# A change to a kernel

A Trainium2 kernel in raw Bass. Each change is traced through the code before it is run; then its result is given, and at the end why.

## The inputs

From the reference program:

~~~python
D_MODEL = 1024
BATCH = 1
SEQ = 1024
DEPTH = 1
RET_HEADS = 4
RET_DK = 128
RET_DV = 256
RET_CHUNK = 128
NSA_HEADS = 8
NSA_KV_GROUPS = 2
NSA_GROUP_HEADS = NSA_HEADS // NSA_KV_GROUPS
NSA_DK = 64
CMP_BLOCK = 32
CMP_STRIDE = 16
CMP_HIDDEN = 256
SEL_BLOCK = 64
SEL_TOPK = 8
WINDOW = 512
D_FF = 2816
CONV_W = 3
EPS = 1e-6
NEG = -1e30
FORCE = 1e9
IN_SIZES = (RET_HEADS * RET_DK, RET_HEADS * RET_DK, RET_HEADS * RET_DV, RET_HEADS * RET_DV,
            NSA_HEADS * NSA_DK,
            NSA_KV_GROUPS * NSA_DK, NSA_KV_GROUPS * NSA_DK, NSA_KV_GROUPS * NSA_DK,
            NSA_KV_GROUPS * NSA_DK, NSA_KV_GROUPS * NSA_DK, NSA_KV_GROUPS * NSA_DK,
            3 * NSA_HEADS, D_MODEL, D_MODEL)
N_IN = sum(IN_SIZES)
_first_inputs = first_inputs
_narrow_inputs = first_inputs
D_MIX = D_MODEL
D_RWKV = D_MIX // 2
D_S5 = D_MIX - D_RWKV
RWKV_HEAD = 64
N_RWKV_HEADS = D_RWKV // RWKV_HEAD
LORA_W = 64
LORA_A = 64
LORA_G = 128
S5_CH = 16
S5_STATE = 64
def setup_inputs(seed=0):
    out = dict(first_inputs(seed))
    for name, value in second_inputs(seed + 1).items():
        if name != "x":
            out[name + "_2"] = value
    return out
def setup_inputs(seed=0):
    import zlib
    import numpy as np
    out = dict(_drawn_inputs(seed))
    spreads = {}
    factors = {'cmp_b1_v': 3.581,
     'b_ada_2': 8.0,
     'rw_w2_2': 8.0,
     'rw_a0_2': 8.0,
     'rw_a2_2': 4.957,
     'rw_k_k_2': 23.07,
     'rw_k_a_2': 7.902,
     'rw_lnx_w_2': 32.166,
     'rw_lnx_b_2': 200.0,
     's5_a_re_2': 64.0,
     's5_a_im_2': 64.0,
     's5_log_dt_2': 64.0,
     's5_b_re_2': 64.0,
     's5_b_im_2': 64.0,
     's5_c_re_2': 64.0,
     's5_c_im_2': 64.0,
     's5_b_glu_2': 28.746,
     's5_gain_2': 24.631}
    for name, (base, spread) in spreads.items():
        noise = np.random.default_rng([zlib.crc32(name.encode()), seed]).standard_normal(out[name].shape)
        drawn = base * np.exp(spread * noise) if base else spread * noise
        out[name] = __import__('jax').numpy.asarray(drawn.astype(out[name].dtype))
    for name, factor in factors.items():
        out[name] = (out[name] * factor).astype(out[name].dtype)
    return out
~~~

## The kernel

This version passes the check below. Parts that the changes do not touch are left out, as marked.

~~~python
from contextlib import ExitStack, contextmanager
import numpy as np
import concourse.bass as bass
from concourse import mybir
P = 128
F32 = mybir.dt.float32
F32R = mybir.dt.float32r
ACT = mybir.ActivationFunctionType
ALU = mybir.AluOpType
AX = mybir.AxisListType.X
S = 1024
D = 1024
KD = D // P
NT = S // P
HALF = 512
NH = S // HALF
# ... lines 17 to 23 left out
RET_H, RET_DK, RET_DV = 4, 128, 256
NSA_H, NSA_G, NSA_D = 8, 2, 64
# ... lines 26 to 28 left out
N_KROWS = N_BLK + 2
WINDOW = 512
# ... lines 31 to 35 left out
GP = S5_G // 2
STEP = 8
NCK = S // STEP
KB = 1024
ARENA = 17 * KB
NORM_AT = 176
# ... lines 42 to 44 left out
    def at(self, name, kib, shape, dtype=F32):
        return self.nc.alloc_sbuf_tensor_at(name, shape, dtype, offset=ARENA + int(kib * KB))
@contextmanager
def phase(nc, names, banks=()):
    with ExitStack() as ctx:
        sems = {n: nc.alloc_semaphore(name=f"{n}_{nc.next_id()}") for n in names.split()}
        psum = {n: ctx.enter_context(nc.psum_tensor(f"{n}_{nc.next_id()}", shape, dt)) for n, shape, dt in banks}
# ... lines 52 to 58 left out
    def do(self, ins):
        self.n += 1
        ins.then_inc(self.sem, 1)
        return ins
# ... lines 63 to 78 left out
def pairs(eng, n, body, between=None):
    def both_parities(p):
        for b in range(2):
            body(p, b)
# ... lines 83 to 108 stand in the diff
                tiles, view = (KD, then) if u == n_units else (k_tiles, weight(u))
                sp.dma_start(raw[b][:, 0:tiles, :], view).then_inc(s[f"weight_loaded{b}"], 16)
        @block.gpsimd
        def _(pool):
# ... lines 113 to 119 stand in the diff
                pool.wait_ge(s[f"hi_done{b}"], nth(u))
                nc.gpsimd.tensor_tensor(w_lo[b][:, 0:tiles, :], raw[b][:, 0:tiles, :], w_hi[b][:, 0:tiles, :],
                                        ALU.subtract).then_inc(s[f"split_done{b}"], 1)
                if norm and u == norm.pool_unit:
                    norm.pool_part(pool)
        @block.tensor
        def _(pe):
            for u in range(n_units):
                b = u % 2
                if u >= ready_units:
# ... lines 130 to 135 stand in the diff
def pool_high(nc, out, x, one):
    return nc.gpsimd.tensor_tensor(out, x, one.unsqueeze(2).broadcast_to(x.shape), ALU.mult)
def three_pass(nc, acc, w_hi, w_lo, hi, lo, k_tiles, w_cols=slice(0, P), ready=None):
    last = None
# ... lines 140 to 142 left out
        last = tile_products(nc, acc, w_hi, w_lo, hi, lo, k, k_tiles, w_cols)
    return last
def tile_products(nc, acc, w_hi, w_lo, hi, lo, k, k_tiles, w_cols=slice(0, P), halves=NH):
    for i, (w, x) in enumerate(((w_hi, hi), (w_hi, lo), (w_lo, hi))):
        for t in range(halves):
            last = nc.tensor.matmul(acc[:, t, :], w[:, k, w_cols], x[:, k, t * HALF:(t + 1) * HALF],
                                    start=(k == 0 and i == 0), stop=(k == k_tiles - 1 and i == 2))
    return last
# ... lines 151 to 154 left out
PRM = {}
# ... lines 156 to 159 left out
    PRM[_name] = _row
    _row += _n
ADA = 256
PRM_ROWS = 2
PRM_COLS = ADA + 48 + 80
# ... lines 165 to 172 left out
        self.nc, self.env, self.ins = nc, env, ins
# ... lines 174 to 192 left out
        nc, env, stats = self.nc, self.env, self.stats
# ... lines 194 to 219 left out
        nc, env, stats = self.nc, self.env, self.stats
# ... lines 221 to 246 left out
            nc.vector.tensor_tensor(env["lo"][:, :, c], self.mid[i % 2][:], env["hi"][:, :, c], ALU.subtract).then_inc(s["lo_done"], 1)
# ... lines 248 to 262 left out
        nc.vector.tensor_copy(env["prm"][:, 0:PRM_ROWS * P], rows_ps.rearrange("p r c -> p (r c)")).then_inc(s["prm_done"], 1)
# ... lines 264 to 292 left out
def rms_programs(nc, mem, env, block, s, tot, name, at, tails, act_middle=None, ready_sums=None):
    xT, ones, ident = env["xT"], env["ones"], env["ident"]
    sq = [mem.at(f"{name}_sq{b}", at + 4 * b, [P, S]) for b in range(2)]
    sums = ready_sums or mem.at(f"{name}_sums", at + 8, [P, S])
# ... lines 297 to 302 left out
    def _(act):
        for k in range(0 if ready_sums else KD):
            b = k % 2
            if k >= 2:
                act.wait_ge(s["summed"], k - 1)
            nc.scalar.activation(sq[b][:], xT[:, k, :], ACT.Square).then_inc(s[f"squared{b}"], 1)
        act.wait_ge(s["norm_step"], 2)
        nc.scalar.activation(compact[:], compact[:], ACT.Sqrt).then_inc(s["root_done"], 1)
        act.wait_ge(s["root_turned"], 1)
        nc.scalar.activation(row[:], tot[0:NT, 1, 0:P], ACT.Copy).then_inc(s["row_done"], 1)
        if act_middle:
            act_middle(act)
        if act_tail:
            act_tail(act)
    @block.vector
    def _(dve):
        for k in range(0 if ready_sums else KD):
            dve.wait_ge(s[f"squared{k % 2}"], k // 2 + 1)
            if k == 0:
                nc.vector.tensor_copy(sums[:], sq[0][:]).then_inc(s["summed"], 1)
            else:
                dve.wait_ge(s["summed"], k)
                nc.vector.tensor_tensor(sums[:], sums[:], sq[k % 2][:], ALU.add).then_inc(s["summed"], 1)
        dve.wait_ge(s["total"], 1)
        steps = Steps(dve, s["norm_step"])
        steps.link(nc.vector.tensor_scalar(compact[:], tot[:, 0, 0:NT], 1.0 / D, EPS, ALU.mult, ALU.add))
        steps.do(nc.vector.reciprocal(compact[:], compact[:]))
        dve.wait_ge(s["rstd_done"], 1)
        dve_tail(dve)
# ... lines 332 to 349 left out
    def __init__(self, nc, mem, env, name, gain=None, scale=None, shift=None, sums=None):
        self.nc, self.mem, self.env, self.name, self.gain, self.scale, self.shift = nc, mem, env, name, gain, scale, shift
        self.sums = sums
    def programs(self, block, s, tot, at, act_middle=None):
        nc, prm, xT, gain, scale, shift = self.nc, self.env["prm"], self.env["xT"], self.gain, self.scale, self.shift
        hi = self.env["hi"]
# ... lines 356 to 380 left out
        nc, hi, lo = self.nc, self.env["hi"], self.env["lo"]
# ... lines 382 to 385 left out
        nc, hi, lo = self.nc, self.env["hi"], self.env["lo"]
        for k in range(1, KD):
            pool.wait_ge(self.s["hi_done"], k + 1)
            nc.gpsimd.tensor_tensor(lo[:, k, :], self.mid[k % 2][:], hi[:, k, :], ALU.subtract).then_inc(self.s["lo_done"], 1)
# ... lines 390 to 396 left out
        nc, prm, xT, hi = self.nc, self.env["prm"], self.env["xT"], self.env["hi"]
        ones, ident = self.env["ones"], self.env["ident"]
        gain, scale, shift, name = self.gain, self.scale, self.shift, self.name
# ... lines 400 to 403 left out
        first, second = compact[:, 0:NT], compact[:, NT:2 * NT]
# ... lines 405 to 421 left out
        def _(act):
            act.wait_ge(s["norm_step"], 7)
            nc.scalar.activation(compact[:], compact[:], ACT.Sqrt).then_inc(s["root_done"], 1)
            act.wait_ge(s["root_turned"], 1)
            nc.scalar.activation(row[:], tot[0:2 * NT, 1, 0:P], ACT.Copy).then_inc(s["row_done"], 1)
            act.wait_ge(s["ada_ready"], 2)
            for k in range(KD):
                act.wait_ge(s["mid_done"], k + 1)
                nc.scalar.activation(mid[k % 2][:], mid[k % 2][:], ACT.Identity, bias=prm[:, shift + k:shift + k + 1],
                                     scale=prm[:, scale + k:scale + k + 1]).then_inc(s["modulated"], 1)
                act.wait_ge(s["modulated"], k + 1)
                nc.scalar.activation(hi[:, k, :], mid[k % 2][:], ACT.Copy).then_inc(s["hi_done"], 1)
# ... lines 434 to 460 left out
def norm_out(nc, mem, env, name, gain, out, sums):
    xT, prm, ident, ones = env["xT"], env["prm"], env["ident"], env["ones"]
# ... lines 463 to 466 left out
    TURNS = 3
    banks = [("tot", [P, HALF], F32)] + [(f"turn{b}", [P, KD, P], F32) for b in range(TURNS)]
    with phase(nc, "gains_ready total norm_step root_done stored turned0 turned1 turned2 read0 read1 read2 ", banks) as (block, s, ps):
        tot = ps["tot"]
        @block.tensor
        def _(pe):
            for i in range(NT):
                last = nc.tensor.matmul(tot[:, i:i + 1], sums[:, i * P:(i + 1) * P], ones[:, 0:1], start=True, stop=True)
            last.then_inc(s["total"], 1)
            pe.wait_ge(s["gains_ready"], KD)
            for i in range(NT):
                b = i % TURNS
                if i >= TURNS:
                    pe.wait_ge(s[f"read{b}"], i // TURNS)
                for k in range(KD):
                    last = nc.tensor.matmul(ps[f"turn{b}"][:, k, :], xT[:, k, i * P:(i + 1) * P], diag[k][:], start=True, stop=True)
                last.then_inc(s[f"turned{b}"], 1)
        @block.vector
        def _(dve):
            for k in range(KD):
                nc.vector.tensor_scalar(diag[k][:], ident[:], prm[:, gain + k:gain + k + 1], None, ALU.mult).then_inc(s["gains_ready"], 1)
            steps = Steps(dve, s["norm_step"])
            dve.wait_ge(s["total"], 1)
            steps.link(nc.vector.tensor_scalar(compact[:], tot[:, 0:NT], 1.0 / D, EPS, ALU.mult, ALU.add))
            steps.do(nc.vector.reciprocal(compact[:], compact[:]))
            dve.wait_ge(s["root_done"], 1)
            for i in range(1, NT, 2):
                b = i % TURNS
                dve.wait_ge(s[f"turned{b}"], i // TURNS + 1)
                nc.vector.tensor_scalar(rows[i][:].rearrange("p (k f) -> p k f", k=KD), ps[f"turn{b}"][:], compact[:, i:i + 1], None,
                                        ALU.mult).then_inc(s[f"read{b}"], 1)
        @block.scalar
        def _(act):
            act.wait_ge(s["norm_step"], 2)
            nc.scalar.activation(compact[:], compact[:], ACT.Sqrt).then_inc(s["root_done"], 1)
            act.wait_ge(s["root_done"], 1)
            for i in range(0, NT, 2):
                b = i % TURNS
                act.wait_ge(s[f"turned{b}"], i // TURNS + 1)
                nc.scalar.activation(rows[i][:].rearrange("p (k f) -> p k f", k=KD), ps[f"turn{b}"][:], ACT.Copy,
                                     scale=compact[:, i:i + 1]).then_inc(s[f"read{b}"], 1)
        @block.sync
        def _(sp):
            for i in range(NT):
# ... lines 511 to 517 stand in the diff
        @block.scalar
        def _(act):
            for u in range(KD):
                act.wait_ge(s[f"acc_read{u % 2}"], u // 2 + 1)
                if u > 0:
                    act.wait_ge(s["sum_done"], u)
                nc.scalar.activation(sq[:], xT[:, u, :], ACT.Square).then_inc(s["square_done"], 1)
        @block.vector
        def _(dve):
# ... lines 527 to 537 left out
            def add_square(u):
                dve.wait_ge(s["square_done"], u + 1)
                if u == 0:
                    nc.vector.tensor_copy(sums[:], sq[:]).then_inc(s["sum_done"], 1)
                else:
                    dve.wait_ge(s["sum_done"], u)
                    nc.vector.tensor_tensor(sums[:], sums[:], sq[:], ALU.add).then_inc(s["sum_done"], 1)
            for u in range(KD):
# ... lines 546 to 552 stand in the diff
ADA_W = 2 * P
def feed_forward(nc, mem, env, name, up, down, kind, norm, sums, gate=None, w_ada=None):
    xT, prm, hi, lo = env["xT"], env["prm"], env["hi"], env["lo"]
    C = FT // 2
    at = 104
    raw = [mem.at(f"{name}_raw{b}", at + 4 * b, [P, KD, P]) for b in range(2)]
    w_hi = [mem.at(f"{name}_whi{b}", at + 8 + 4 * b, [P, KD, P], F32R) for b in range(2)]
    w_lo = [mem.at(f"{name}_wlo{b}", at + 16 + 4 * b, [P, KD, P], F32R) for b in range(2)]
# ... lines 561 to 578 left out
    banks = [(n, [P, NH, HALF], F32) for n in ("up0", "up1", "dn0", "dn1")]
    with phase(nc, names, banks) as (block, s, ps):
        acc = [ps["up0"], ps["up1"]]
# ... lines 582 to 646 left out
        def _(pool):
            def split_up(c, j):
                for i in range(2):
                    pool.wait_ge(s[f"up_done{i}"], 2 * c + j)
                    pool.wait_ge(s[f"up_hi{i}"], 2 * c + j + 1)
                    nc.gpsimd.tensor_tensor(w_lo[i][:], raw[i][:], w_hi[i][:], ALU.subtract).then_inc(s[f"up_split{i}"], 1)
            def split_down(d):
                pool.wait_ge(s["chunk_done"], d)
                pool.wait_ge(s["down_hi"], d + 1)
                nc.gpsimd.tensor_tensor(d_lo[:], d_raw[:], d_hi[:], ALU.subtract).then_inc(s["down_split"], 1)
            turns(pool, split_up, split_down, norm.pool_part)
# ... lines 658 to 871 left out
def projections_and_retention(nc, mem, env, w_in, projT, Y, s5d, N_, selT, ocmp, then, ins):
    prm, ident, hi, lo = env["prm"], env["ident"], env["hi"], env["lo"]
    N = len(PROJ_UNITS)
# ... lines 875 to 879 left out
    at = 104
    raw, w_hi, w_lo = mem.weights
# ... lines 882 to 892 left out
    col = mem.at("ret_col", 205, [P, 2 * RET_H])
# ... lines 894 to 934 left out
    before = mem.at("cmp_before", 196, [P, N_BLK, N_BLK])
# ... lines 936 to 953 left out
    banks = [("acc0", [P, NH, HALF], F32), ("acc1", [P, NH, HALF], F32), ("tot", [P, NH, HALF], F32), ("turn", [P, HALF], F32), ("s5", [P, HALF], F32)]
    with phase(nc, names, banks) as (block, s, ps):
        acc = [ps["acc0"], ps["acc1"]]
# ... lines 957 to 1820 left out
        self.nc, self.x, self.hi, self.lo = nc, x, hi, lo
    def programs(self, block, s, tot, at):
        nc, x, hi, lo = self.nc, self.x, self.hi, self.lo
        self.s = s
        @block.scalar
        def _(act):
            for k in range(KD):
                nc.scalar.activation(hi[:, k, :], x(k), ACT.Copy).then_inc(s["hi_done"], 1)
        @block.vector
        def _(dve):
            for k in range(KD):
                dve.wait_ge(s["hi_done"], k + 1)
                nc.vector.tensor_tensor(lo[:, k, :], x(k), hi[:, k, :], ALU.subtract).then_inc(s["lo_done"], 1)
# ... lines 1834 to 1842 left out
    low, blk = slice(0, NSA_D), slice(NSA_D, NSA_D + N_KROWS)
# ... lines 1844 to 1848 left out
    SEMS = "keys_in keys_high keys_rest edges_in query_in query_step query_split "
# ... lines 1850 to 1852 left out
        self.N, self.projT, self.selT, self.ins = N, projT, selT, ins
        self.one = mem.one
        self.raw = [mem.at(f"nsa_kraw{j}", 168 + 8 * j, [P, NSA_G, S]) for j in range(2)]
    def programs(self, block, s, tot, at):
        super().programs(block, s, tot, at)
        nc, N, raw, projT, ins = self.nc, self.N, self.raw, self.projT, self.ins
        rows = NSA_D + N_KROWS
        low = slice(0, NSA_D)
        @block.gpsimd
        def _(pool):
            for j, t in enumerate((KS, KW)):
                k = projT[t * P:(t + 1) * P, :].rearrange("(g d) t -> d g t", d=NSA_D)
                pool.dma_start(raw[j][low], k).then_inc(s["keys_in"], 16)
                pool.dma_start(raw[j][NSA_D:rows], ins[("k_krows", "k_wrows")[j]]).then_inc(s["keys_in"], 16)
            load_queries(nc, pool, N["qh"][0], projT, self.selT, ins, 0, s["query_in"])
            pool.dma_start(N["edges"][:], ins["k_edges"]).then_inc(s["edges_in"], 16)
            pool.dma_start(N["eye"][:], ins["k_ident"]).then_inc(s["edges_in"], 16)
            pool.wait_ge(s["edges_in"], 32)
        @block.scalar
        def _(act):
            act.wait_ge(s["lo_done"], KD)
            for j, (both_parts, blk) in enumerate(((N["ks_both"], N["ks_blk"]), (N["kw_both"], N["kw_blk"]))):
                act.wait_ge(s["keys_in"], 64)
                nc.scalar.activation(both_parts[low], raw[j][low], ACT.Copy).then_inc(s["keys_high"], 1)
                nc.scalar.activation(blk[0:rows], raw[j][0:rows], ACT.Copy).then_inc(s["keys_rest"], 1)
        @block.vector
        def _(dve):
            for j, both_parts in enumerate((N["ks_both"], N["kw_both"])):
                dve.wait_ge(s["keys_high"], j + 1)
                nc.vector.tensor_tensor(both_parts[NSA_D:P], raw[j][low], both_parts[low], ALU.subtract).then_inc(s["keys_rest"], 1)
# ... lines 1883 to 1904 left out
def nsa_attend(nc, mem, env, N, projT, selT, ocmp, then, ins):
    ident, hi, lo = env["ident"], env["hi"], env["lo"]
# ... lines 1907 to 1910 left out
    raw, w_hi, w_lo = (x[0][:, 0:4, :] for x in mem.weights)
    names = both("q_in q_split scores_done max_done exp_done inverted scaled grouped group_copied o_done o_read") + "o_in0 o_in1 o_in2 o_in3 o_in4 o_in5 o_in6 o_in7 vector_step pool_step weight_loaded weight_high weight_split"
    banks = [(f"sc{r}", [P, S], F32) for r in range(2)] + [(f"{n}{r}", [P, HALF], F32) for n in ("pt", "ob") for r in range(2)]
    JOBS = [(h, i, r) for h in range(NSA_H) for i in range(NT) for r in range(2)]
    NJ, PER_HEAD = len(JOBS), 2 * NT
    first = lambda i, r: 0 if r == 0 else max(0, i - WINDOW // P)
    tiles = lambda i, r: i + 1 - first(i, r)
    GROUPS, before = [], []
# ... lines 1919 to 1922 left out
    NG = len(GROUPS)
# ... lines 1924 to 1928 left out
        def _(sp):
            sp.dma_start(raw, then).then_inc(s["weight_loaded"], 16)
            for h in range(1, NSA_H):
                p, b = divmod(h, 2)
                before_it = p - 1 + b
                if before_it > 0:
                    sp.wait_ge(s[f"q_split{b}"], before_it)
                load_queries(nc, sp, qh[b], projT, selT, ins, h, s[f"q_in{b}"])
                if h == 1:
                    for i in range(NT):
                        sp.dma_start(N["o"][:, i, :], ocmp[:, i, :]).then_inc(s[f"o_in{i}"], 16)
# ... lines 1940 to 1952 left out
            nc.gpsimd.tensor_tensor(w_lo, raw, w_hi, ALU.subtract).then_inc(s["weight_split"], 1)
# ... lines 1954 to 2079 left out
def gated_epilogue(nc, mem, name, gate, store=None, other=None, split=None):
# ... lines 2081 to 2083 left out
    st = [mem.at(f"{name}_stage{b}", (128 if store is not None else 92) + 4 * b, [P, S]) for b in range(2)]
    halves = lambda x: x.rearrange("p (h t) -> p h t", h=NH)
    def epilogue(block, s, acc, ps):
# ... lines 2087 to 2104 left out
        def _(dve):
            def body(p, b):
# ... lines 2107 to 2112 left out
                if store is None:
# ... lines 2114 to 2121 left out
                    nc.vector.tensor_tensor(tile(m_lo), st[b][:], tile(m_hi), ALU.subtract).then_inc(s["vector_step"], 1)
                    dve.wait_ge(s["vector_step"], u + 1)
            pairs(dve, KD, body)
    return epilogue
L = 64
RWKV_TILES = 4
# ... lines 2128 to 2133 stand in the diff
        lora=mem.at("rw_lora", 202.5, [P, S]),
        glo=mem.at("rw_glo", 36, [P, S]),
        wa2=mem.at("rw_wa2", 197, [P, HALF]),
        g2=mem.at("rw_g2", 199, [P, HALF]),
# ... lines 2138 to 2146 left out
    sp.dma_start(rw["g2"][:], ins["rw_g2_2"].rearrange("a k n -> (a k) n")).then_inc(sem, 16)
    for name in ("masks", "eye2", "pick", "blockmeans", "blockones"):
        sp.dma_start(rw[name][:], ins[f"k_{name}"]).then_inc(sem, 16)
def rwkv_bank_uses():
    at, count = {}, {b: 0 for b in RWKV_BANKS}
    def use(banks, *key):
        for b in banks.split():
            at[(b, *key)] = count[b]
            count[b] += 1
# ... lines 2156 to 2161 left out
    T = RWKV_TILES
# ... lines 2163 to 2215 left out
    for c in range(9, 15):
        use("X0", "scan", T - 1, c)
    use("W0 W1", "y", T - 1)
    use("W0 W1", "mean", T - 1)
# ... lines 2220 to 2228 stand in the diff
    GT, H, ST, eyew = (mem.at(f"rw_{n}", 4 * i, [P, 16, L]) for i, n in enumerate(("GT", "H", "ST", "eyew")))
    rh = mem.at("rw_rh", 16, [P, S])
    Y = [mem.at(f"rw_y{b}", 20 + 4 * b, [P, S]) for b in range(2)]
# ... lines 2232 to 2240 left out
    bonus = [big(f"bonus{b}", 160 + 4 * b) for b in range(3)]
    X0 = [mem.at(f"rw_X{g}", 172 + 2 * g, [P, 2, 2, 2, L]) for g in range(4)]
# ... lines 2243 to 2246 left out
    gate_w, gate_b = (mem.at(f"rw_gate_{n}", 128 + 4 * i, [P, S]) for i, n in enumerate("wb"))
    blockmeans, blockones, glo, lora, wa2, g2, eye2, pick, masks = (rw[n] for n in "blockmeans blockones glo lora wa2 g2 eye2 pick masks".split())
    neg_k, one_less = (mem.at(f"rw_{n}", 201.5 + 0.125 * i, [P, 4]) for i, n in enumerate(("neg_k", "one_less")))
    k16, v16 = (mem.at(f"rw_{n}", 201.75 + 0.125 * i, [P, 16]) for i, n in enumerate(("k16", "v16")))
    krow, vrow = (mem.at(f"rw_{n}", (196.5, 202)[i], [16, P]) for i, n in enumerate(("krow", "vrow")))
    col = lambda name, f: prm[:, PRM[name] + f:PRM[name] + f + 1]
# ... lines 2253 to 2266 stand in the diff
        def written(eng, b, *key):
            eng.wait_ge(s[f"written_{b}"], at[(b, *key)] + 1)
        def taken(eng, b, *key):
            eng.wait_ge(s[f"read_{b}"], at[(b, *key)] + 1)
        @block.sync
        def _(sp):
            c = s["const_in"]
            for f in range(T):
# ... lines 2275 to 2279 left out
                sp.dma_start(k[:], zT[(f + ZK) * P:(f + ZK + 1) * P, :]).then_inc(s["key_in"], 16)
# ... lines 2281 to 2283 left out
                for dst, t in ((R[f % 2], ZR), (v, ZV)):
                    sp.dma_start(dst[:], zT[(f + t) * P:(f + t + 1) * P, :]).then_inc(s["z_in"], 16)
# ... lines 2286 to 2294 stand in the diff
            def half_products(name, f, w, x):
                for t in range(NH):
                    free(pe, f"W{t}", name, f)
                    nc.tensor.matmul(W[:, t, :], w, x[:, halves[t]], start=True, stop=True).then_inc(s[f"written_W{t}"], 1)
# ... lines 2299 to 2316 left out
            def spread(name, f, x):
# ... lines 2318 to 2490 left out
            def deviations(f):
                taken(pe, "X1", "var_row", f)
                spread("spread", f, vrow)
# ... lines 2494 to 2501 stand in the diff
                        scan(f - 1, n + 1)
                    if f + 1 < T:
# ... lines 2504 to 2581 left out
                if f > 0:
                    gates(f - 1)
            for c in range(9, 15):
# ... lines 2585 to 2597 stand in the diff
                for t in range(NH):
                    written(act, f"W{t}", "decay", f)
                    nc.scalar.activation(sig[:, halves[t]], W[:, t, :], ACT.Sigmoid, bias=col("rw_w0_2", f)).then_inc(s[f"read_W{t}"], 1)
            def rate(f):
                for t in range(NH):
                    written(act, f"W{t}", "rate", f)
                    nc.scalar.activation(a[:, halves[t]], W[:, t, :], ACT.Sigmoid, bias=col("rw_a0_2", f)).then_inc(s[f"read_W{t}"], 1)
# ... lines 2605 to 2659 left out
            def affine(f):
                for t in range(NH):
# ... lines 2662 to 2669 stand in the diff
                nc.scalar.activation(tile_of(hi, f), Y[f % 2][:], ACT.Copy).then_inc(s["high"], 1)
            def between(f, n2, i):
# ... lines 2672 to 2707 left out
            for f in range(T):
# ... lines 2709 to 2724 left out
                inverse(f, 1)
                solved(f, 1)
# ... lines 2727 to 2732 stand in the diff
            weighed_gate(T - 1, 1)
            row("var_row", T - 1, vrow)
            for t in range(NH):
                act.wait_ge(s["y_last"], t + 1)
                nc.scalar.activation(hi[:, T - 1, halves[t]], Y[(T - 1) % 2][:, halves[t]], ACT.Copy).then_inc(s["high"], 1)
        @block.gpsimd
        def _(pool):
# ... lines 2740 to 2774 left out
            def low(f):
                pool.wait_ge(s["high"], f + 1)
                nc.gpsimd.tensor_tensor(tile_of(lo, f), Y[f % 2][:], tile_of(hi, f), ALU.subtract).then_inc(s["low"], 1)
# ... lines 2778 to 2780 left out
            for f in range(T):
# ... lines 2782 to 2784 left out
                if f > 1:
                    low(f - 2)
                if f + 1 < T:
                    decay_before(f + 1)
# ... lines 2789 to 2799 stand in the diff
            tt = lambda o, x, y, op: nc.vector.tensor_tensor(o, x, y, op)
            def running(f):
# ... lines 2802 to 2860 left out
            def transitions(f, n2):
                n, bank = ("Q", QB) if n2 else ("X", X)
# ... lines 2863 to 2889 left out
            def y_inverse(f):
                written(dve, "X1", "var", f)
                nc.vector.tensor_scalar(v16[:], X[:, 1, 0:16], 64e-5, None, ALU.add).then_inc(s["read_X1"], 1)
                taken(dve, "X1", "var", f)
                nc.vector.reciprocal(v16[:], v16[:]).then_inc(s["y_inv"], 1)
            def scaled(f):
                for t in range(NH):
                    written(dve, f"W{t}", "spread", f)
# ... lines 2898 to 2905 stand in the diff
                    written(dve, f"W{t}", "gate", f)
                    tt(Y[f % 2][:, halves[t]], Y[f % 2][:, halves[t]], W[:, t, :], ALU.mult).then_inc(s[f"read_W{t}"], 1)
            nc.vector.tensor_scalar(neg_k[:], prm[:, PRM["rw_k_k_2"]:PRM["rw_k_k_2"] + 4], -1.0, None, ALU.mult)
            nc.vector.tensor_scalar(one_less[:], prm[:, PRM["rw_k_a_2"]:PRM["rw_k_a_2"] + 4], -1.0, 1.0, ALU.mult, ALU.add).then_inc(s["consts_done"], 1)
# ... lines 2910 to 2996 left out
            dve.wait_ge(s["y_squared"], T)
            for t in range(NH):
# ... lines 2999 to 3004 stand in the diff
                taken(dve, f"W{t}", "spread", T - 1)
                tt(y[:, halves[t]], y[:, halves[t]], gate_b[:, halves[t]], ALU.add).then_inc(s["y_last"], 1)
            for t in range(NH):
                dve.wait_ge(s["high"], T + t)
                tt(lo[:, T - 1, halves[t]], y[:, halves[t]], hi[:, T - 1, halves[t]], ALU.subtract).then_inc(s["low"], 1)
def projections2_and_s5(nc, mem, env, w_in2, proj2T, uperm, yperm, xsave, gated, gate_rs, s5d, sums, rw, ins):
    prm, hi, lo, xT = env["prm"], env["hi"], env["lo"], env["xT"]
    units = list(range(UU, N_PROJ2)) + [ZLO, ZG] + list(range(ZLO))
    opened = {ZLO: rw["lora"], ZG: rw["glo"]}
    N, NU, NG = N_PROJ2 + 4, N_PROJ2 - UU, 4
# ... lines 3015 to 3019 left out
    zz = mem.at("glu_zz", 136, [P, NG, S])
# ... lines 3021 to 3026 left out
    rs = mem.at("glu_rs", 24, [P, S])
    compact = mem.at("glu_compact", 28, [P, NT])
    row = mem.at("glu_row", 28.5, [NT, P])
    raw = [mem.at(f"proj2_raw{b}", 104 + 4 * b, [P, KD, P]) for b in range(2)]
    w_hi = [mem.at(f"proj2_whi{b}", 112 + 4 * b, [P, KD, P], F32R) for b in range(2)]
    w_lo = [mem.at(f"proj2_wlo{b}", 120 + 4 * b, [P, KD, P], F32R) for b in range(2)]
# ... lines 3033 to 3045 left out
    W = mem.at("s5_W", 184, [P, 2, GP, NCK])
    norm = TwoNorms(nc, mem, env, "norm_mix2", gain=PRM["norm_final"], scale=ADA + 8, shift=ADA, sums=sums)
# ... lines 3048 to 3055 left out
    banks = [("acc0", [P, NH, HALF], F32), ("acc1", [P, NH, HALF], F32), ("tot", [P, NH, HALF], F32), ("zy", [P, NH, HALF], F32)]
    with phase(nc, names, banks) as (block, s, ps):
        acc = [ps["acc0"], ps["acc1"]]
# ... lines 3059 to 3275 left out
        def _(dve):
# ... lines 3277 to 3357 left out
            nc.vector.tensor_scalar(compact[:], ps["tot"][:, 0, 0:NT], 1.0 / HALF, EPS, ALU.mult, ALU.add).then_inc(s["gate_inverse"], 1)
            dve.wait_ge(s["gate_inverse"], 1)
# ... lines 3360 to 3366 stand in the diff
        self.zz = mem.at("mix2_gated", 136, [P, 4, S])
        self.rs = mem.at("mix2_rs", 152, [P, S])
    def load(self, sp, sem):
# ... lines 3370 to 3397 stand in the diff
    h = np.arange(RET_H, dtype=f)
    lg = np.log1p(-np.exp2(-5.0 - h)).astype(f)
    pos = np.arange(P, dtype=f)
    diff = pos[None, :] - pos[:, None]
    scale = f(RET_DK) ** f(-0.5)
# ... lines 3403 to 3452 left out
def build(nc, ins, out):
    mem = Memory(nc)
    env = dict(
        xT=mem.at("xT", 0, [P, KD, S]),
        prm=mem.at("prm", 32, [P, PRM_COLS]),
        ident=mem.at("ident", 34, [P, P]),
        ones=mem.at("ones", 35, [P, P]),
        hi=mem.at("h_hi", 40, [P, KD, S], F32R),
        lo=mem.at("h_lo", 72, [P, KD, S], F32R),
    )
    mem.one = env["ones"][:, 0:1]
    mem.weights = [[mem.at(f"{n}{b}", at + 4 * b, [P, KD, P], F32 if n == "raw" else F32R) for b in range(2)]
                   for n, at in (("raw", 104), ("whi", 112), ("wlo", 120))]
    h = (env["hi"], env["lo"])
    scratch = lambda name, shape: nc.dram_tensor(name, shape, F32, kind="Internal").ap()
    projT = scratch("projT", [N_PROJ * P, S])
    proj2T = scratch("proj2T", [N_PROJ2 * P, S])
# ... lines 3470 to 3480 left out
    Y = [mem.at(f"ret_Y{h}", 136 + 8 * h, [P, 2, S]) for h in range(RET_H)]
    N = nsa_buffers(mem)
    projections_and_retention(nc, mem, env, w_in, projT, Y, s5d, N, selT, ocmp, columns(ins["w_ret_o"], KD)(0), ins)
    gemm(nc, mem, "ret_out", KD, KD, columns(ins["w_ret_o"], KD), h,
         gated_epilogue(nc, mem, "ret_out", projT[GA * P:(GA + KD) * P, :], store=yaT),
         norm=SplitTilesAndKeys(nc, mem, lambda k: Y[k // 2][:, k % 2, :], env["hi"], env["lo"], N, projT, selT, ins), first=1,
         extra=SplitTilesAndKeys.SEMS)
# ... lines 3488 to 3491 left out
    sums, sums_g = (mem.at(f"square_sums{i}", (36, 202.5)[i], [P, S]) for i in range(2))
# ... lines 3493 to 3495 left out
    feed_forward(nc, mem, env, "ffn", lambda i, f: up[:, :, bass.ds(f * P + i * FT * P, P)], rows(ins["w_down"]), "conv",
                 SplitNorm(nc, mem, env, "norm_ffn", gain=PRM["norm_ffn"], sums=sums), [(None, sums), (PRM["norm_final"], sums_g)],
                 w_ada=ins["w_ada_2"].rearrange("a (k p) n -> (a p) k n", p=P))
    w_in2 = ins["w_in_2"].rearrange("a (k p) n -> (a p) k n", p=P)
# ... lines 3500 to 3507 stand in the diff
    norm_out(nc, mem, env, "final", PRM["final_gain_2"], out, sums)
def kernel(**inputs):
# ... lines 3510 to 3520 left out
~~~

## The check

Each version is built for the chip and then run in the instruction-level simulator with its race detector on. The run must end, and the outputs must be finite and agree with the reference within bounds. A version can fail by a data race, a semaphore race, a deadlock, NaN or inf, wrong values, a read of memory that it has not written, or a refusal by the build. The simulator fills memory that was never written with NaN and refuses most reads of bytes that still belong to an earlier tile.

## Change 1, to the kernel above

~~~diff
--- before.py
+++ after.py
@@ -83,26 +83,28 @@
     repeat(eng, n // 2, both_parities, between)
     if n % 2:
         body(n // 2, 0)
-def gemm(nc, mem, name, n_units, k_tiles, weight, rhs, epilogue, extra="", norm=None, first=None, then=None):
+def gemm(nc, mem, name, n_units, k_tiles, weight, rhs, epilogue, extra="", norm=None, first=None, then=None, begun=None):
     order = (1, 0) if first == 1 else (0, 1)
     raw, w_hi, w_lo = ([x[b] for b in order] for x in mem.weights)
     names = "weight_loaded0 weight_loaded1 hi_done0 hi_done1 split_done0 split_done1 products_done0 products_done1 "
     names += "acc_read0 acc_read1 vector_step scalar_step stored0 stored1 loaded0 loaded1 epilogue_a0 epilogue_a1 epilogue_b0 epilogue_b1 " + extra
     names += RMS_SEMS if norm else ""
-    banks = [(n, [P, NH, HALF], F32) for n in ("acc0", "acc1", "tot")[0:3 if norm else 2]]
+    banks = [(n, [P, NH, HALF], F32) for n in ("acc0", "acc1", "tot")[0:3 if norm else 2]] if begun is None else []
     hi, lo = rhs
     last_unit = n_units + (1 if then is not None else 0)
-    ready_units = 0 if first is None else 1
+    ready_units = 2 if begun else 0 if first is None else 1
     def nth(u):
-        return u // 2 + 1 - (ready_units if u % 2 == 0 else 0)
+        return u // 2 if begun else u // 2 + 1 - (ready_units if u % 2 == 0 else 0)
+    def loads(u):
+        return nth(u) - (1 if begun and u % 2 == 0 else 0)
     assert then is None or n_units % 2 == 0
     with phase(nc, names, banks) as (block, s, ps):
-        acc = [ps["acc0"], ps["acc1"]]
+        acc = [ps["acc0"], ps["acc1"]] if begun is None else begun
         if norm:
-            norm.programs(block, s, ps["tot"], NORM_AT)
+            norm.programs(block, s, ps["tot"] if begun is None else None, NORM_AT)
         @block.sync
         def _(sp):
-            for u in range(ready_units, last_unit):
+            for u in range(ready_units + (1 if begun else 0), last_unit):
                 b = u % 2
                 if u >= 2 and nth(u) > 1:
                     sp.wait_ge(s[f"split_done{b}"], nth(u) - 1)
@@ -113,7 +115,8 @@
             for u in range(ready_units, last_unit):
                 b = u % 2
                 tiles = KD if u == n_units else k_tiles
-                pool.wait_ge(s[f"weight_loaded{b}"], 16 * nth(u))
+                if loads(u) > 0:
+                    pool.wait_ge(s[f"weight_loaded{b}"], 16 * loads(u))
                 if u >= 2:
                     pool.wait_ge(s[f"products_done{b}"], u // 2)
                 pool_high(nc, w_hi[b][:, 0:tiles, :], raw[b][:, 0:tiles, :], mem.one).then_inc(s[f"hi_done{b}"], 1)
@@ -130,6 +133,11 @@
                     pe.wait_ge(s[f"split_done{b}"], nth(u))
                 if u >= 2:
                     pe.wait_ge(s[f"acc_read{b}"], u // 2)
+                if begun and u < 2:
+                    for k in BEGUN_REST:
+                        last = tile_products(nc, acc[b], w_hi[b], w_lo[b], hi, lo, k, k_tiles)
+                    last.then_inc(s[f"products_done{b}"], 1)
+                    continue
                 ready = (lambda k: norm.ready(pe, k)) if norm and u == 0 else None
                 three_pass(nc, acc[b], w_hi[b], w_lo[b], hi, lo, k_tiles, ready=ready).then_inc(s[f"products_done{b}"], 1)
         epilogue(block, s, acc, ps)
@@ -511,7 +519,7 @@
                 sp.wait_ge(s[f"read{i % TURNS}"], i // TURNS + 1)
                 sp.dma_start(o[i], rows[i][:]).then_inc(s["stored"], 16)
             sp.wait_ge(s["stored"], 16 * NT)
-def residual_gemm(nc, mem, env, name, weight, rhs, k_tiles, first, sums, gate=None, norm=None):
+def residual_gemm(nc, mem, env, name, weight, rhs, k_tiles, first, sums, gate=None, norm=None, begun=None):
     xT, prm = env["xT"], env["prm"]
     sq = mem.at(f"{name}_sq", 202.5, [P, S])
     def epilogue(block, s, acc, ps):
@@ -546,7 +554,7 @@
                 add(u)
                 add_square(u)
     gemm(nc, mem, name, KD, k_tiles, weight, rhs, epilogue, extra="square_done sum_done " + (norm.SEMS if norm else ""), first=first,
-         norm=norm)
+         norm=norm, begun=begun)
 def columns(w, k_tiles):
     v = w.rearrange("a (k p) n -> (a p) k n", p=P)
     return lambda u: v[:, :, bass.ds(u * P, P)]
@@ -2128,6 +2136,8 @@
 RWKV_LEVELS = 5
 DECAY = float(np.exp(-0.5))
 LAST_SCAN = (2, 4, 6, 7, 9, 10, 13)
+BEGUN_IN_SCAN = ((0, 0, 0), (0, 0, 1), (0, 1, 0), (0, 1, 1), (1, 0, 0), (1, 0, 1))
+BEGUN_REST = (3, 7)
 RWKV_BANKS = [f"{n}{b}" for n in "XWPQ" for b in range(2)]
 def rwkv_buffers(mem):
     return dict(
@@ -2220,9 +2230,12 @@
     use("X1", "var", T - 1)
     use("X1", "var_row", T - 1)
     use("W0 W1", "spread", T - 1)
-    use("P0 P1", "last_gate", T - 1)
+    use("X0", "last_gate", T - 1, 0)
+    use("X0", "last_gate", T - 1, 1)
+    use("P0 P1", "begun", 0)
+    use("Q0 Q1", "begun", 1)
     return at
-def rwkv(nc, mem, env, zT, rw, ins, then, channel):
+def rwkv(nc, mem, env, zT, rw, ins, then, channel, accs):
     prm, ident, hi, lo, xT = env["prm"], env["ident"], env["hi"], env["lo"], env["xT"]
     T, NL = RWKV_TILES, RWKV_LEVELS
     at = rwkv_bank_uses()
@@ -2253,14 +2266,15 @@
     tile_of = lambda x, f: x[:, f, :]
     rows = [slice(0, L), slice(L, P)]
     halves = [slice(t * HALF, (t + 1) * HALF) for t in range(NH)]
-    raw, w_hi, w_lo = (x[0] for x in mem.weights)
-    names = "weight_loaded weight_high weight_split channel_in " + " ".join(f"written_{b} read_{b}" for b in RWKV_BANKS) + (
+    raw = [mem.weights[0][0], mem.at("rw_next_raw", 156, [P, KD, P])]
+    w_hi, w_lo = mem.weights[1], mem.weights[2]
+    names = "weight_loaded weight_high weight_split channel_in rows_scaled gain_on channel_high channel_low " + " ".join(f"written_{b} read_{b}" for b in RWKV_BANKS) + (
         " const_in z_in consts_done decay_done rate_done keys_raw keys_squared cs_done excl_done e1_done e2_done"
         " excl_exp mix_done bonus_rhs keys_inv keys_root keys_used keys_done r_done bb_done kb_done a_done k_done key_in qt_done eyew_done"
         " st_done y_squared y_inv y_root y_affine y_bonus y_last gate_weighed high low vector_step pool_step")
-    banks = [(n, [P, 2, HALF], F32) for n in "XWPQ"]
+    banks = [(n, [P, 2, HALF], F32) for n in "XW"]
     with phase(nc, names, banks) as (block, s, ps):
-        X, W, PB, QB = (ps[n] for n in "XWPQ")
+        X, W, (PB, QB) = ps["X"], ps["W"], accs
         def free(eng, b, *key):
             if at[(b, *key)] > 0:
                 eng.wait_ge(s[f"read_{b}"], at[(b, *key)])
@@ -2286,9 +2300,14 @@
             for b in ("Q0", "Q1"):
                 written(sp, b, "m", T - 1, 3)
             taken(sp, "X1", "rn", T - 2, 1)
-            sp.dma_start(raw[:], then).then_inc(s["weight_loaded"], 16)
+            sp.dma_start(raw[0][:], then(0)).then_inc(s["weight_loaded"], 16)
+            sp.wait_ge(s["weight_loaded"], 16)
             channel.load(sp, s["channel_in"])
-            sp.wait_ge(s["channel_in"], 32)
+            sp.dma_start(raw[1][:], then(1)).then_inc(s["weight_loaded"], 16)
+            sp.wait_ge(s["weight_split"], 1)
+            sp.wait_ge(s["weight_loaded"], 32)
+            sp.dma_start(raw[0][:], then(2)).then_inc(s["weight_loaded"], 16)
+            sp.wait_ge(s["weight_loaded"], 48)
         CONSTS = 16 * 2
         @block.tensor
         def _(pe):
@@ -2494,8 +2513,22 @@
             def gates(f):
                 half_products("gate", f, g2[:, f * P:(f + 1) * P], glo)
             def last_gate(f, t):
-                free(pe, f"P{t}", "last_gate", f)
-                nc.tensor.matmul(PB[:, t, :], g2[:, f * P:(f + 1) * P], glo[:, halves[t]], start=True, stop=True).then_inc(s[f"written_P{t}"], 1)
+                free(pe, "X0", "last_gate", f, t)
+                nc.tensor.matmul(X[:, 0, :], g2[:, f * P:(f + 1) * P], glo[:, halves[t]], start=True, stop=True).then_inc(s["written_X0"], 1)
+            def begun(u, k, part=range(NH)):
+                n, bank = (("P", PB), ("Q", QB))[u]
+                if k == 0:
+                    for t in part:
+                        free(pe, f"{n}{t}", "begun", u)
+                    pe.wait_ge(s["weight_split"], u + 1)
+                    pe.wait_ge(s["low"], 2)
+                if k == 2:
+                    pe.wait_ge(s["low"], 3)
+                if k > 3:
+                    pe.wait_ge(s["channel_low"], k - 3)
+                for t in part:
+                    for i, (w, x) in enumerate(((w_hi[u], hi), (w_hi[u], lo), (w_lo[u], hi))):
+                        nc.tensor.matmul(bank[:, t, :], w[:, k, :], x[:, k, halves[t]], start=(k == 0 and i == 0), stop=False)
             def between(f, n2, n):
                 if n2 == 0:
                     if f > 0 and n < 14:
@@ -2585,13 +2618,21 @@
                 scan(T - 1, c)
                 if c == 11:
                     outputs(T - 1, 0)
+                u, kt, t = BEGUN_IN_SCAN[c - 9]
+                begun(u, kt, (t,))
             outputs(T - 1, 1)
+            begun(1, 1)
             means(T - 1)
             last_gate(T - 1, 0)
             variances(T - 1)
             last_gate(T - 1, 1)
+            begun(0, 2)
             var_row(T - 1)
             deviations(T - 1)
+            begun(1, 2)
+            for kt in (4, 5, 6):
+                for u in range(2):
+                    begun(u, kt)
         @block.scalar
         def _(act):
             def decay(f):
@@ -2662,8 +2703,8 @@
                     taken(act, f"W{t}", "spread", f)
                 nc.scalar.activation(Y[f % 2][:], Y[f % 2][:], ACT.Identity, bias=col("rw_lnx_b_2", f), scale=col("rw_lnx_w_2", f)).then_inc(s["y_affine"], 1)
             def weighed_gate(f, t):
-                written(act, f"P{t}", "last_gate", f)
-                nc.scalar.activation(gate_w[:, halves[t]], PB[:, t, :], ACT.Copy, scale=col("rw_lnx_w_2", f)).then_inc(s["gate_weighed"], 1)
+                written(act, "X0", "last_gate", f, t)
+                nc.scalar.activation(gate_w[:, halves[t]], X[:, 0, :], ACT.Copy, scale=col("rw_lnx_w_2", f)).then_inc(s["gate_weighed"], 1)
             def high(f):
                 for t in range(NH):
                     taken(act, f"W{t}", "gate", f)
@@ -2727,6 +2768,14 @@
                 if f > 0:
                     affine(f - 1)
             high(T - 2)
+            for b in ("X0", "X1"):
+                written(act, b, "rn", T - 1, 1)
+            for j in range(4):
+                c = PRM["s5_gain_2"] + j
+                act.wait_ge(s["rows_scaled"], j + 1)
+                nc.scalar.activation(channel.zz[:, j, :], channel.zz[:, j, :], ACT.Copy, scale=prm[:, c:c + 1]).then_inc(s["gain_on"], 1)
+                act.wait_ge(s["gain_on"], j + 1)
+                nc.scalar.activation(hi[:, 4 + j, :], channel.zz[:, j, :], ACT.Copy).then_inc(s["channel_high"], 1)
             squares(T - 1)
             weighed_gate(T - 1, 0)
             y_root(T - 1)
@@ -2789,11 +2838,25 @@
                     scaled(f + 1)
                 if f > 0:
                     with_bonus(f - 1)
-            pool.wait_ge(s["weight_loaded"], 16)
-            pool_high(nc, w_hi[:], raw[:], mem.one).then_inc(s["weight_high"], 1)
-            pool.wait_ge(s["weight_high"], 1)
-            nc.gpsimd.tensor_tensor(w_lo[:], raw[:], w_hi[:], ALU.subtract).then_inc(s["weight_split"], 1)
+            for u in range(2):
+                pool.wait_ge(s["weight_loaded"], 16 * u + 16)
+                pool_high(nc, w_hi[u][:], raw[u][:], mem.one).then_inc(s["weight_high"], 1)
+                pool.wait_ge(s["weight_high"], u + 1)
+                nc.gpsimd.tensor_tensor(w_lo[u][:], raw[u][:], w_hi[u][:], ALU.subtract).then_inc(s["weight_split"], 1)
+            pool.wait_ge(s["channel_in"], 32)
+            for j in range(4):
+                nc.gpsimd.tensor_tensor(channel.zz[:, j, :], channel.zz[:, j, :], channel.rs[:], ALU.mult).then_inc(s["rows_scaled"], 1)
             low(T - 2)
+            for b in ("X0", "X1"):
+                written(pool, b, "rn", T - 1, 1)
+            for b in ("Q0", "Q1"):
+                written(pool, b, "gh", T - 1, 1)
+            for j in range(4):
+                if j == 3:
+                    for t in range(NH):
+                        written(pool, f"W{t}", "spread", T - 1)
+                pool.wait_ge(s["channel_high"], j + 1)
+                nc.gpsimd.tensor_tensor(lo[:, 4 + j, :], channel.zz[:, j, :], hi[:, 4 + j, :], ALU.subtract).then_inc(s["channel_low"], 1)
         @block.vector
         def _(dve):
             st = Steps(dve, s["vector_step"])
@@ -2898,8 +2961,8 @@
                     tt(Y[f % 2][:, halves[t]], Y[f % 2][:, halves[t]], W[:, t, :], ALU.mult).then_inc(s[f"read_W{t}"], 1)
             def gated_bonus(f, t):
                 dve.wait_ge(s["gate_weighed"], t + 1)
-                st.do(nc.vector.scalar_tensor_tensor(out=gate_b[:, halves[t]], in0=bonus[f % 3][:, halves[t]], scalar=col("rw_lnx_b_2", f),
-                                                     in1=PB[:, t, :], op0=ALU.add, op1=ALU.mult))
+                nc.vector.scalar_tensor_tensor(out=gate_b[:, halves[t]], in0=bonus[f % 3][:, halves[t]], scalar=col("rw_lnx_b_2", f),
+                                               in1=X[:, 0, :], op0=ALU.add, op1=ALU.mult).then_inc(s["read_X0"], 1)
             def gated(f):
                 dve.wait_ge(s["y_bonus"], f + 1)
                 for t in range(NH):
@@ -2999,6 +3062,7 @@
                 dve.wait_ge(s["gate_weighed"], t + 1)
                 st.do(tt(y[:, halves[t]], y[:, halves[t]], gate_w[:, halves[t]], ALU.mult))
             st.wait()
+            taken(dve, "X0", "last_gate", T - 1, 1)
             for t in range(NH):
                 written(dve, f"W{t}", "spread", T - 1)
                 tt(y[:, halves[t]], y[:, halves[t]], W[:, t, :], ALU.mult).then_inc(s[f"read_W{t}"], 1)
@@ -3360,7 +3424,7 @@
             nc.vector.reciprocal(compact[:], compact[:]).then_inc(s["gate_inverse"], 1)
             read(N - 1)
 class GatedTiles:
-    SEMS = "x_back0 x_back1 gated_scaled "
+    SEMS = "x_back0 x_back1 "
     pool_unit = 1
     def __init__(self, nc, mem, env, gated, gate_rs, xsave):
         self.nc, self.env, self.gated, self.gate_rs, self.xsave = nc, env, gated, gate_rs, xsave
@@ -3370,28 +3434,15 @@
         sp.dma_start(self.zz[:], self.gated).then_inc(sem, 16)
         sp.dma_start(self.rs[:], self.gate_rs).then_inc(sem, 16)
     def programs(self, block, s, tot, at):
-        nc, prm, hi, lo, zz, rs, xT = self.nc, self.env["prm"], self.env["hi"], self.env["lo"], self.zz, self.rs, self.env["xT"]
-        self.s = s
+        xT = self.env["xT"]
         @block.scalar
         def _(act):
             for i in range(2):
                 act.dma_start(xT[:, 4 * i:4 * i + 4, :], self.xsave[:, 4 * i:4 * i + 4, :]).then_inc(s[f"x_back{i}"], 16)
-            for k in range(4):
-                act.wait_ge(s["gated_scaled"], k + 1)
-                nc.scalar.activation(hi[:, 4 + k, :], zz[:, k, :], ACT.Copy).then_inc(s["hi_done"], 1)
-        @block.vector
-        def _(dve):
-            for k in range(4):
-                c = PRM["s5_gain_2"] + k
-                nc.vector.scalar_tensor_tensor(out=zz[:, k, :], in0=zz[:, k, :], scalar=prm[:, c:c + 1], in1=rs[:],
-                                               op0=ALU.mult, op1=ALU.mult).then_inc(s["gated_scaled"], 1)
-                dve.wait_ge(s["hi_done"], k + 1)
-                nc.vector.tensor_tensor(lo[:, 4 + k, :], zz[:, k, :], hi[:, 4 + k, :], ALU.subtract).then_inc(s["lo_done"], 1)
     def pool_part(self, pool):
         pass
     def ready(self, pe, k):
-        if k >= 4:
-            pe.wait_ge(self.s["lo_done"], k - 3)
+        pass
 def constants():
     f = np.float32
     c = {"k_ident": np.eye(P, dtype=f)}
@@ -3500,8 +3551,10 @@
     rw = rwkv_buffers(mem)
     projections2_and_s5(nc, mem, env, w_in2, proj2T, uperm, yperm, xsave, gated, gate_rs, s5d, (sums, sums_g), rw, ins)
     channel = GatedTiles(nc, mem, env, gated, gate_rs, xsave)
-    rwkv(nc, mem, env, proj2T, rw, ins, columns(ins["w_out_2"], KD)(0), channel)
-    residual_gemm(nc, mem, env, "mix2_out", columns(ins["w_out_2"], KD), h, KD, 0, sums, gate=ADA + 16, norm=channel)
+    with nc.psum_tensor("begun0", [P, NH, HALF], F32) as first_acc, nc.psum_tensor("begun1", [P, NH, HALF], F32) as second_acc:
+        accs = (first_acc, second_acc)
+        rwkv(nc, mem, env, proj2T, rw, ins, columns(ins["w_out_2"], KD), channel, accs)
+        residual_gemm(nc, mem, env, "mix2_out", columns(ins["w_out_2"], KD), h, KD, 0, sums, gate=ADA + 16, norm=channel, begun=accs)
     up2 = [ins[n].rearrange("a (k p) n -> (a p) k n", p=P) for n in ("ffn_w_gate_2", "ffn_w_up_2")]
     feed_forward(nc, mem, env, "ffn2", lambda i, f: up2[i][:, :, bass.ds(f * P, P)], rows(ins["ffn_w_down_2"]), "silu",
                  SplitNorm(nc, mem, env, "norm_ffn2", scale=ADA + 32, shift=ADA + 24, sums=sums), [(None, sums)], gate=ADA + 40)
~~~

### Trace

1. The hunks in order.
- `gemm`: new `begun`; no banks when set; `ready_units = 2`; `nth(u) = u // 2`; `loads(u)`; sync starts at unit 3; units 0 and 1 multiply only `BEGUN_REST = (3, 7)`.
- `residual_gemm`: passes `begun`.
- Constants `BEGUN_IN_SCAN`, `BEGUN_REST`; `rwkv_bank_uses`: `last_gate` moves from P0/P1 to X0 twice, with `begun` uses on P and Q.
- `rwkv`: `raw[1]` at 156 KiB (4 KiB); two `w_hi`/`w_lo`; new semaphores; P and Q banks come from `accs`.
- Sync: three weight loads. PE: `last_gate` in X0, `begun`. ACT: gain and high of the channel tiles. Pool: two splits, row scale, channel low. DVE: `gated_bonus` reads X0.
- `GatedTiles`: compute removed, `x_back` loads kept. `build`: two PSUM tensors opened around both phases.

2. PSUM space. Each bank entry `[P, 2, 512]` fp32 is 4 KiB per partition. `rwkv` uses X, W (8 KiB) plus accs (8 KiB), which is 16 KiB and fits. In the gemm, `banks` is empty and acc is `begun`. `ps["tot"] if begun is None else None` avoids the missing key, and the new `programs` uses no `tot`. The printed epilogue lines of `residual_gemm` do not show `ps["tot"]`. This closes.

3. Which k tiles are multiplied? In the scan: (0,0) both halves, (0,1) both halves, (1,0) both halves. Later come `begun(1, 1)`, `begun(0, 2)`, `begun(1, 2)`, then k = 4, 5, 6 for both. The rest is 3 and 7. Each unit gets 0..7 once. `start` holds only for k = 0, i = 0, per half, and each half is its own 2 KiB bank. In the rest, `tile_products` starts nothing at k = 3 and stops at k = 7, i = 2. Flags close.

4. Counts in the gemm. Order is (0, 1) as first = 0. Unit 2: `nth(2) = 1`, `loads(2) = 0`, so no load wait; raw[0] was filled by `then(2)`, and the sync engine in `rwkv` waits `weight_loaded` 48 before the phase ends. Unit 3: sync `nth(3) = 1`, no wait, loads `mem.weights[0][1]`; pool waits `16 * loads(3) = 16`. Unit 4: sync waits `split_done0 >= 1`, met by unit 2's split; `loads(4) = 1`, first load on b = 0. Unit 5: `nth = 2`, waits `split_done1 >= 1`; `loads = 2`. Unit 6: `split_done0 >= 2`, loads 2. Unit 7: loads 3. All agree.
 PE: unit 2 waits `split_done0 >= nth(2) = 1` and `acc_read0 >= 1`. Pool at unit 2 waits `products_done0 >= 1`, given by the rest of unit 0. These close. The phase boundary itself is in left-out lines, but each weight has been split before PE's `weight_split` waits.

5. Does unit 3's load into raw buffer 1 at 108 clash with anything? In `rwkv`, `raw[1]` lies at 156, a separate place, and the gemm starts afterward. `bonus` starts at 160, and 152..156 is `mix2_rs`, so 156..160 borders both. What held 156..160 earlier in `rwkv` stands in left-out lines 2232 to 2240. The load is issued after sync's waits on the Q banks and X1, and the earlier `raw[0]` and zz loads relied on such waits.

6. Sync order: `then(0)`, wait 16, channel loads, `then(1)`, wait `weight_split >= 1`, wait 32, `then(2)` into raw[0]. Is raw[0] still read then? `weight_split` 1 is the pool's subtract of unit 0, the last reader of `raw[0]`. Waits of 16, 32 and 48 each occur with one outstanding load: `then(1)` starts after 16 was met, `then(2)` after 32. So no count is filled by mixed DMAs. `channel_in` has two loads and one full wait of 32, so no race. Sync no longer waits `channel_in` itself, but pool does.

7. New weight buffers: w_hi[1] at 116 and w_lo[1] at 124, up to 128. Formerly only 112..116 and 120..124 were written here. `gate_w` begins at 128. Who else uses 116 and 124, or 108, during `rwkv`? The left-out allocations 2232 to 2240 decide it. Pool writes w_hi[0], then w_hi[1] after `weight_loaded` 32, with sync's waits on the Q banks and X1 ahead of it.

8. X0 reuse. Uses on X0: the scan ends at c = 14, then possibly others, then `last_gate` 0 and 1. The order in `rwkv_bank_uses`, after `var_row` and `spread`, matters only per bank; the X1 entries do not shift X0. `mean` uses W0 W1 and var uses X1. PE: `last_gate(T-1, 0)` waits `read_X0 >= n`, with n the count of prior uses. `written_X0` reaches n + 1. ACT waits n + 1, copies, increments `gate_weighed`. DVE `gated_bonus(f, 0)` waits `gate_weighed >= 1`, reads X0, then increments `read_X0`. ACT and DVE reads of one bank are ordered by that wait, so no bank conflict. `last_gate` 1 waits `read_X0 >= n + 1`. All one-increment.
 Deadlock? ACT's `weighed_gate(T-1, 1)` comes after `y_root`; DVE's `gated_bonus(·, 1)` must come in some order. PE: `last_gate 0`, `variances`, `last_gate 1`, `var_row`. `last_gate 1` now needs DVE to have done `gated_bonus 0` before PE goes to `var_row`. `var_row` turns `y_root`'s output. ACT order: `squares`, `weighed_gate 0`, `y_root`, `weighed_gate 1`, `row`. `y_root` needs DVE's `y_inverse`, which needs `variances` only, already issued by PE. DVE's placing of the two `gated_bonus` calls is left out (2910 to 2996); if both were before `y_inverse`, then bonus 1 would need `gate_weighed` 2, which ACT gives only after `y_root`, a cycle already in the earlier version. So at most bonus 0 stands before it, and the order is live.

9. The bank X0 and X1 are distinct 2 KiB banks (`X[:, 0, :]` and `X[:, 1, :]`). PE's variance into X1 while DVE reads X0 is no conflict.

10. `st.do` was removed from `gated_bonus`. The last step then reads gate_b only after `taken(dve, "X0", "last_gate", T - 1, 1)`, which requires both bonus increments on X0. `st.wait()` covers `gate_w` multiplies. `Steps` counts its own `do`s, so dropping two leaves it consistent. The add reading `gate_b` stands after. Closed by that `taken` line.

11. ACT loop: waits `written X0/X1 "rn" T-1, 1`, then `rows_scaled >= j + 1`, scales zz, waits `gain_on`, copies to hi[4 + j]. Pool scales rows after `channel_in` 32. Pool's `rows_scaled` loop ends before `low(T - 2)`, which needs `high` from ACT `high(T-2)`, earlier in ACT's stream. Pool's `channel_high` waits follow. No cycle: ACT's loop needs only pool's earlier work, and pool gets there without ACT's later work provided `with_bonus` and such are served by ACT before `high(T - 2)`. However, does the wait on `rn` (T-1, 1) hang? PE writes it in the scan stretch before the tail, and PE's tail `begun` waits come later or during.

12. PE in the scan: `begun(0, 0, (0,))` at c = 9 waits `free P0`, `weight_split >= 1` and `low >= 2`. `low` is counted by pool: `low(f - 2)` for f > 1 in the loop. With T = 4: f = 2 gives low(0), f = 3 gives low(1), so `low` is 2 before the tail. `weight_split` 1 comes after loads that wait on PE products `m` (T-1, 3) and read `rn` (T-2, 1), plus the sync lines partly left out. Those are before PE's c = 9. c = 13 and 14, unit 1, need `weight_split` 2: `then(1)` comes after the channel loads were issued; fine. k = 1 relies on `low` 2 from k = 0 on the same engine, or the same unit: `begun(0, 1, ·)` follows (0, 0); good.
 Could pool be stuck before its split? Its loop at f = 3 ends with `with_bonus(2)`, on inputs from earlier; the previous version had the same order, but the result was needed only by the end. Now PE at c = 9 needs it. Pool's final iteration must not need PE's scan c >= 9 of T-1. `with_bonus(f - 1)` at f = 3 concerns tile 2, and `scaled(f + 1)` does not occur. `low(1)` concerns tile 1. Lines 2782 to 2784 and 2740 to 2774 are left out; nothing printed there needs tile 3's scan.

13. `free(P, "begun")`: the count of P uses before must all be read. P0, P1 `at` for begun 0 replaces the former `last_gate` count, which was free earlier than tail; formerly it was after the scan. Are P's last uses read before c = 9? Scan writes go to X0 (`use("X0", "scan", T - 1, c)`), and sync already waits Q `m` (T-1, 3). If any P/Q use came in the outputs after c = 9, the table order (9..15, then y) would list it after; the list printed shows W only. `gh` on Q for T-1 is earlier. The body of `outputs(T - 1, 0)` at c = 11 is left out, and use lists for it show "y" on W0 W1. Closed for printed lines.

14. `begun(0, 2)` waits `low >= 3`, from pool's `low(T - 2)`, needing `high` 3 from ACT's `high(T - 2)`, which waits `taken W "gate"` of tile 2 by DVE. PE issues `gates(T-2)` in the stretch before c = 9 as printed (`if f > 0: gates(f - 1)`). So `high` comes without what PE issues after its `range(9, 15)` loop. But is `begun(0, 2)` between `last_gate 1` and `var_row` safe? Pool reaches `low(T-2)` after the row scale, with no dependence on `var_row`. Closed.
 `begun(u, 4)` waits `channel_low >= 1`, k = 5 needs 2, k = 6 needs 3. Pool's third is j = 2; j = 3 waits `written W "spread" T-1`, written by `deviations`, which precedes on PE. No cycle.

15. Hazards on hi/lo tiles 4..7: hi at 40 + 16 = 56..72, lo at 88..104. The rwkv buffers `rw_glo` sit at 36..40; X-group buffers overlapping 56..104 are in left-out allocations. The odd waits (`rn` for hi, `rn` and Q `gh` for lo tiles, `spread` for lo[7] at 100..104) name the last readers: `spread` written implies PE has read its operand from there. That looks like aliasing handled per tile. For lo[7], `spread` products read `vrow` and another buffer; the waits run on `written`, a PE completion.

16. The rest in the gemm needs k = 3 of hi and lo and k = 7: DVE's final `low` writes and pool's j = 3 are in the earlier phase. The accumulators' pending groups continue across the phase on the same tensors. `x_back` loads on the ACT queue remain, waited on in left-out lines. The gemm's `norm` branch on pool: `norm.pool_unit = 1` is never reached as units start at 2, and `pool_part` is empty. `norm.ready` is used only when u == 0, never reached past `continue`.

17. Semaphore `gain_on`, `channel_high`, `rows_scaled` and `channel_low` have one incrementing engine each. `low` has two: pool to 3, then DVE in the last loop. PE waits `low >= 3`. DVE increments after `high >= T`, that is 4. Is DVE's increment ordered after pool's third? ACT's `high(T-2)` gives `high` 3, pool's `low(T-2)` follows on its own; DVE's `low` could come once ACT gives 4, after `y_last`. `y_last` follows `spread`, whose PE writes in `deviations` follow `begun(0, 2)`, which waited `low >= 3`. So DVE's increments come after pool's third. That closes it.

18. Weighing: counts, flags and PSUM ownership agree through every printed trip. The riskiest new access is the early channel tiles and second weight buffers over scan storage, guarded by waits such as `written(pool, f"W{t}", "spread", T - 1)`; the allocations behind them are not printed. The forecast is a pass, with a race on an unseen alias as the main remaining risk.

Verdict before the run: it passes the check (chance of passing: 70 in 100).

### Result

The version passed the check.

## Why change 1 passed

A near version read memory that it had not written, or went out of bounds:

~~~text
RuntimeError: Attempt to read data for psum tensor acc0_24979 (id: 31) accessed memory that's potentially conflicting with
  - P_18462 (line 51, 
~~~

From that version to this one (the hunks that bear on the fault; 3 others are left out):

~~~diff
--- before.py
+++ after.py
@@ -90,5 +90,5 @@
     names += "acc_read0 acc_read1 vector_step scalar_step stored0 stored1 loaded0 loaded1 epilogue_a0 epilogue_a1 epilogue_b0 epilogue_b1 " + extra
     names += RMS_SEMS if norm else ""
-    banks = [(n, [P, NH, HALF], F32) for n in ("acc0", "acc1", "tot")[0:3 if norm else 2]]
+    banks = [(n, [P, NH, HALF], F32) for n in ("acc0", "acc1", "tot")[0:3 if norm else 2]] if begun is None else []
     hi, lo = rhs
     last_unit = n_units + (1 if then is not None else 0)
@@ -100,7 +100,7 @@
     assert then is None or n_units % 2 == 0
     with phase(nc, names, banks) as (block, s, ps):
-        acc = [ps["acc0"], ps["acc1"]]
+        acc = [ps["acc0"], ps["acc1"]] if begun is None else begun
         if norm:
-            norm.programs(block, s, ps["tot"], NORM_AT)
+            norm.programs(block, s, ps["tot"] if begun is None else None, NORM_AT)
         @block.sync
         def _(sp):
@@ -2236,5 +2236,5 @@
     use("Q0 Q1", "begun", 1)
     return at
-def rwkv(nc, mem, env, zT, rw, ins, then, channel):
+def rwkv(nc, mem, env, zT, rw, ins, then, channel, accs):
     prm, ident, hi, lo, xT = env["prm"], env["ident"], env["hi"], env["lo"], env["xT"]
     T, NL = RWKV_TILES, RWKV_LEVELS
@@ -2273,7 +2273,7 @@
         " excl_exp mix_done bonus_rhs keys_inv keys_root keys_used keys_done r_done bb_done kb_done a_done k_done key_in qt_done eyew_done"
         " st_done y_squared y_inv y_root y_affine y_bonus y_last gate_weighed high low vector_step pool_step")
-    banks = [(n, [P, 2, HALF], F32) for n in "PQXW"]
+    banks = [(n, [P, 2, HALF], F32) for n in "XW"]
     with phase(nc, names, banks) as (block, s, ps):
-        X, W, PB, QB = (ps[n] for n in "XWPQ")
+        X, W, (PB, QB) = ps["X"], ps["W"], accs
         def free(eng, b, *key):
             if at[(b, *key)] > 0:
@@ -3552,6 +3552,8 @@
     projections2_and_s5(nc, mem, env, w_in2, proj2T, uperm, yperm, xsave, gated, gate_rs, s5d, (sums, sums_g), rw, ins)
     channel = GatedTiles(nc, mem, env, gated, gate_rs, xsave)
-    rwkv(nc, mem, env, proj2T, rw, ins, columns(ins["w_out_2"], KD), channel)
-    residual_gemm(nc, mem, env, "mix2_out", columns(ins["w_out_2"], KD), h, KD, 0, sums, gate=ADA + 16, norm=channel, begun=True)
+    with nc.psum_tensor("begun0", [P, NH, HALF], F32) as first_acc, nc.psum_tensor("begun1", [P, NH, HALF], F32) as second_acc:
+        accs = (first_acc, second_acc)
+        rwkv(nc, mem, env, proj2T, rw, ins, columns(ins["w_out_2"], KD), channel, accs)
+        residual_gemm(nc, mem, env, "mix2_out", columns(ins["w_out_2"], KD), h, KD, 0, sums, gate=ADA + 16, norm=channel, begun=accs)
     up2 = [ins[n].rearrange("a (k p) n -> (a p) k n", p=P) for n in ("ffn_w_gate_2", "ffn_w_up_2")]
     feed_forward(nc, mem, env, "ffn2", lambda i, f: up2[i][:, :, bass.ds(f * P, P)], rows(ins["ffn_w_down_2"]), "silu",
~~~

The easiest place to break is the accumulation left open between two phases. `begun` in `rwkv` issues its matmuls with `stop=False` for k tiles 0, 1, 2, 4, 5 and 6. The gemm's `BEGUN_REST = (3, 7)` finishes the sums, and `start` is true only for k = 0, i = 0. The partial sums must therefore stay in the same PSUM tensors under a live allocation.

`with nc.psum_tensor("begun0", [P, NH, HALF], F32) as first_acc, ...` spans both calls. `(PB, QB)` comes from `accs`, the gemm takes `begun` as `acc`, and its `banks` becomes `[]`.

The near version gave `rwkv` its own banks through `"PQXW"` and let the gemm allocate `acc0`, `acc1` and `tot` again. Its message names a read of `acc0_24979` that conflicts with `P_18462`: the bytes still belonged to the earlier tensor P. `acc0` is another tensor than P, so matching addresses did not carry ownership across. The rule comes from the check's text (most reads of bytes that still belong to an earlier tile are refused) and from the message. The message is cut off, so which instruction read `acc0` is not shown; likely it is the first accumulating matmul of the rest.

On a chip. No chip run of this version is shown, and a pass in the simulator leaves that open.

The trace in hindsight. The forecast was right. Steps 2, 3 and 16 decide it: `banks` is empty, acc is `begun`, each k tile is used once with one start per bank, and the groups continue "across the phase on the same tensors". Step 2's sum holds: X and W 8 KiB plus accs 8 KiB fill the 16 KiB.

Step 13 is wrong where it writes "9..15": the printed loop is `range(9, 15)`, so c runs 9 to 14.

Steps 5, 7, 8, 12, 13 and 15 rested partly on left-out allocations, orders or bank uses. The pass settles for the simulator that raw at 156 and the weight buffers at 116 and 124 meet no race, and that the X0 order is live.

To carry over. When a PSUM accumulation is begun in one phase and finished in the next, check that one allocation spans both and that both use the same tensor, since a new tensor at the same address counts as another tile's bytes.
